# A change to a kernel

A Trainium2 kernel in raw Bass for eight cores. Each change is traced through the code before it is run; then its result is given, and at the end why.

## The inputs

From the reference program:

~~~python
D_MODEL = 1024
BATCH = 8
SEQ = 2048
DEPTH = 1
DEC_BATCH = 128
DEC_SEQ = 8
PAST_LEN = 16384
PAGE_SIZE = 128
D_CONV = D_MODEL
CONV_WIDTH = 3
POOL_WINDOWS = (2, 4, 8, 16)
N_POOL_GROUPS = len(POOL_WINDOWS)
D_POOL = D_MODEL
POOL_GROUP = D_POOL // N_POOL_GROUPS
POOL_BUF = max(POOL_WINDOWS) - 1
D_FF = 4 * D_MODEL
D_IN_ALL = 3 * D_CONV + D_POOL + 2 * D_MODEL
EPS = 1e-6
kernel_name = "gated_conv_pool_hybrid_step"
def setup_inputs(seed: int = 0) -> dict:
    key = jax.random.key(seed)
    ks = jax.random.split(key, 16)
    n = jax.random.normal
    f32 = jnp.float32
    return {
        "x_prompt": n(ks[0], (BATCH, SEQ, D_MODEL), f32),
        "x_sample": n(ks[1], (DEC_BATCH, DEC_SEQ, D_MODEL), f32),
        "state_conv": n(ks[2], (DEPTH, DEC_BATCH, CONV_WIDTH - 1, D_CONV), f32),
        "state_pool": n(ks[3], (DEPTH, DEC_BATCH, POOL_BUF, D_POOL), f32),
        "g_pre_mix": 1.0 + 0.05 * n(ks[4], (DEPTH, D_MODEL), f32),
        "w_in": n(ks[5], (DEPTH, D_MODEL, D_IN_ALL), f32) * D_MODEL ** -0.5,
        "b_gate": 0.1 * n(ks[6], (DEPTH, 2 * D_MODEL), f32),
        "w_conv": n(ks[7], (DEPTH, CONV_WIDTH, D_CONV), f32) * CONV_WIDTH ** -0.5,
        "w_out_conv": n(ks[8], (DEPTH, D_CONV, D_MODEL), f32) * D_CONV ** -0.5,
        "w_pool_group": n(ks[9], (DEPTH, N_POOL_GROUPS, POOL_GROUP, POOL_GROUP), f32) * POOL_GROUP ** -0.5,
        "pool_scale": 1.0 + 0.05 * n(ks[10], (DEPTH, D_POOL), f32),
        "w_o": n(ks[11], (DEPTH, D_MODEL, D_MODEL), f32) * D_MODEL ** -0.5,
        "g_post_mix": 1.0 + 0.05 * n(ks[12], (DEPTH, D_MODEL), f32),
        "g_pre_mlp": 1.0 + 0.05 * n(ks[13], (DEPTH, D_MODEL), f32),
        "w_up": n(ks[14], (DEPTH, D_MODEL, D_FF), f32) * D_MODEL ** -0.5,
        "w_down": n(ks[15], (DEPTH, D_FF, D_MODEL), f32) * D_FF ** -0.5,
        "g_post_mlp": 1.0 + 0.05 * n(jax.random.fold_in(key, 99), (DEPTH, D_MODEL), f32),
    }
~~~

## The kernel

This version passes the check below. Parts that the changes do not touch are left out, as marked.

~~~python
import numpy as np
from contextlib import ExitStack
import concourse.bass as bass
import concourse.mybir as mybir
from concourse.bass_utils import run_bass_kernel_spmd
F32 = mybir.dt.float32
BF16 = mybir.dt.bfloat16
ALU = mybir.AluOpType
AF = mybir.ActivationFunctionType
SZ = {F32: 4, BF16: 2}
D = 1024
KC = 8
# ... lines 13 to 25 left out
O_SPT = O_T + 24832
O_M = O_SPT + 7680
O_S = O_M + 18432
AR_BYTES = 210112
NCH = 33
O_W = 138432
LOW = 8
O_WPG = O_W + NCH * 2048
SLOT = {}
# ... lines 35 to 48 left out
def mix_no(m, tg):
    return 2 * m + tg if tg < 2 else 16 + 3 * m + (tg - 2)
def tile_group(i):
    return i // 4
def program_order():
# ... lines 54 to 71 left out
    s.append(("xtr", 0))
# ... lines 73 to 75 left out
    s.append(("xtr", 1))
    s.append(("cbanks", ((0, 0),)))
    tiles(0, 0)
    s.append(("xtr", 2))
    tiles(0, 1)
    tiles(1, 0)
    s.append(("xnorm", 3))
    tiles(1, 1)
    tiles(0, 2)
    tiles(1, 2)
    s.append(("xtr", 3))
    tiles(2, 0, 1, 2)
    s.append(("cmm", 0, 0, 384, 512, (0, 1, 2)))
    s.append(("xnorm", 4))
    s.append(("cew_a", 0, 0))
    s.append(("cbanks", ((1, 0),)))
    s.append(("cmm", 1, 0, 0, 512, (0,)))
    s.append(("xtr", 4))
    s.append(("cmm", 1, 0, 0, 512, (1, 2)))
    s.append(("cew_b", 0, 0))
    s.append(("xnorm", 5))
    s.append(("xnorm", 6))
    s.append(("cbanks", ((0, 1),)))
    s.append(("cmm", 0, 1, 0, 128, (0, 1, 2)))
    s.append(("xtr", 5))
# ... lines 101 to 106 stand in the diff
    s.append(("cmm", 0, 1, 256, 384, (0, 1, 2)))
    s.append(("xtr", 7))
    s.append(("cmm", 0, 1, 384, 512, (0, 1, 2)))
    weights(*[("a", 0, j, c) for j in range(4, 8) for c in range(3)])
    s.append(("wpg",))
    s.append(("cew_a", 1, 0))
    s.append(("cew_b", 1, 0))
    s.append(("cew_a", 0, 1))
    s.append(("cew_b", 0, 1))
    def conv(j, tg):
        s.append(("cbanks", ((j, tg),)))
        s.append(("cmm", j, tg, 0, TGS[tg][1], (0, 1, 2)))
        s.append(("cew_a", j, tg))
        s.append(("cew_b", j, tg))
    conv(1, 1)
    weights(("u", 0, 0), ("m", 0, 0))
    conv(2, 0)
    conv(2, 1)
    ahead = {0: [("u", 0, 1)], 2: [("m", 0, 1)], 4: [("m", 0, 2), ("u", 0, 2)], 6: [("m", 0, 3)], 8: [("m", 0, 4)]}
    for n, (j, tg) in enumerate((j, tg) for j in range(3, 8) for tg in (0, 1)):
        weights(*ahead.get(n, ()))
        if n < 9:
            s.append(("xnorm", 8 + n))
# ... lines 130 to 143 stand in the diff
    ahead = {(1, 0): [("m", 0, 5)], (2, 0): [("m", 0, 6), ("m", 0, 7)], (3, 0): [("a", 1, 0)],
             (4, 0): [("a", 1, 1), ("a", 1, 2)], (5, 0): [("a", 1, 3)], (6, 0): [("a", 1, 4)], (7, 0): [("o", 0)]}
    for m in range(8):
        for tg in HTG[0]:
            weights(*ahead.get((m, tg), ()))
# ... lines 149 to 154 stand in the diff
        for tg in HTG[1]:
            weights(*ahead.get((j, tg), ()))
            conv(j, tg)
            if tg == 2 and j > 0:
                s.append(("second", j - 1))
            elif tg == 3:
                s.append(("mixout", j))
                s.append(("first", j))
    weights(("u", 1, 2))
    for j in range(2):
        for tg in HTG[1]:
            s.append(("u", j, tg))
            if (j, tg) == (0, 3):
                s.append(("second", 7))
    ahead = {(0, 2): [("m", 1, 3)], (1, 2): [("m", 1, 4)], (2, 2): [("u", 1, 3), ("m", 1, 5)], (3, 2): [("m", 1, 6)],
             (4, 2): [("m", 1, 7)]}
    for m in range(8):
        for tg in HTG[1]:
            weights(*ahead.get((m, tg), ()))
            if (m, tg) == (6, 2):
                s.append(("upload", 0, 0))
            s.append(("m", m, tg))
            if m < 6:
                s.append(("u", m + 2, tg))
            if (m, tg) == (5, 4):
                s.append(("states",))
                for t in (8, 9, 10, 11, 12, 16):
                    s.append(("xr", t))
# ... lines 183 to 186 left out
    for n, i in enumerate(range(8, NT)):
        if n == 1:
            s.append(("upload", 0, 1))
        if n == 0:
            for t in (13, 14, 15):
                s.append(("xr", t))
# ... lines 193 to 286 left out
        self.wait = {}
# ... lines 288 to 290 left out
    def take(self, key, after, hold=False):
# ... lines 292 to 307 left out
def plan_banks(order):
    B = Banks()
    for u in order:
        kind, a = u[0], u[1:]
# ... lines 312 to 314 left out
        elif kind == "xtr":
            B.take(("xtr", a[0]), (("evT", a[0]),))
            B.end(("xtr", a[0]))
# ... lines 318 to 326 left out
        elif kind == "m":
            for c, end in enumerate(("sig", "sig", "mA", "mB")):
                B.take(("m",) + a + (c,), ((end, mix_no(*a), c) if c < 2 else (end, mix_no(*a)),))
# ... lines 330 to 384 left out
def prod(xs):
    r = 1
    for x in xs:
        r *= int(x)
    return r
class Events:
# ... lines 391 to 401 left out
    def tick(self, engine, *event):
        return self.up(engine + "_done", 1, event)
    def land(self, buffer, *event):
        return self.up("dma_" + buffer, 16, event)
    def at(self, *event):
        name, value = self.known[event] if self.known is not None else ("pe_done", 1)
        return self.sem(name), value
# ... lines 409 to 412 left out
    def wait_ge(self, sem, value):
        if self.seen.get(sem.name, 0) < value:
            self.seen[sem.name] = value
            self.eng.wait_ge(sem, value)
def view(t, boff, dt, shape):
    n = prod(shape)
    e0 = boff // 2
    ap = t[:, e0:e0 + n * SZ[dt] // 2]
    if dt != BF16:
        ap = ap.bitcast(dt)
    if len(shape) == 2:
        ap = ap.rearrange("p (a b) -> p a b", b=shape[1])
    elif len(shape) == 3:
        ap = ap.rearrange("p (a b c) -> p a b c", b=shape[1], c=shape[2])
    return ap
def write_program(nc, known):
    def din(name, shape):
        return nc.dram_tensor(name, list(shape), F32, kind="ExternalInput").ap()
    def dout(name, shape):
        return nc.dram_tensor(name, list(shape), F32, kind="ExternalOutput").ap()
    x_p = din("x_p", [NP, D])
    x_s = din("x_s", [128, D])
# ... lines 435 to 440 stand in the diff
    w_a = din("w_a", [8, 128, 3, 1024])
    w_u = din("w_u", [4, 128, 2, 1024])
    w_m = din("w_m", [8, 128, 3, 1024])
    w_pg = din("w_pg", [128, 2048])
    w_o = din("w_o", [2, 128, 4096])
    w_up3 = din("w_up3", [8, 128, 3072])
    w_up1 = din("w_up1", [8, 128, 1024])
    w_dn = din("w_dn", [4, 4, 128, 2048])
    y_p = dout("y_p", [NP, D])
    y_s = dout("y_s", [128, D])
    ncp = dout("ncp", [128, KC * 2])
    npp = dout("npp", [128, KC * 15])
    ncs = dout("ncs", [128, KC * 32])
    nps = dout("nps", [128, KC * 240])
    x1_d = nc.dram_tensor("x1_d", [NT, 128, D], F32, kind="Internal").ap()
    def x_rows(i):
        return x_p[i * 128:(i + 1) * 128, :] if i < 16 else x_s[:, :]
    def y_rows(i):
        return y_p[i * 128:(i + 1) * 128, :] if i < 16 else y_s[:, :]
    def to_all(v):
        return bass.AP(v.tensor, 0, [[0, 128], [1, D]])
    stack = ExitStack()
    with stack:
# ... lines 464 to 473 left out
        EV = Events(nc, stack, known)
        at, tick, land = EV.at, EV.tick, EV.land
        ORDER = program_order()
        BANK = plan_banks(ORDER)
        def arv(off, dt, shape):
            return view(AR, off, dt, shape)
# ... lines 480 to 484 left out
        def h_tile(i):
            h = 0 if i < 8 else 1
            l = i * 128 - HBASE[h]
            return HH[h][:, :, l:l + 128]
        ApT = arv(O_A, BF16, [KC, 1152])
        mgT = arv(O_M, BF16, [KC, 1152])
# ... lines 491 to 493 left out
            return CS[:, col:col + n]
        stat_col = {}
        def stat(*key):
            if key not in stat_col:
                stat_col[key] = len(stat_col) % NSTAT
            return STAT[:, stat_col[key]:stat_col[key] + 1]
        for u in ORDER:
            if u[0] == "xnorm":
                stat("x", u[1])
            elif u[0] == "first":
                stat("mix", u[1])
            elif u[0] == "second":
                stat("x1", u[1])
            elif u[0] == "d3" and u[1] == 1:
                stat("y", 16)
            elif u[0] == "d5":
                for i in range(4):
                    stat("y", 8 * u[1] + i)
                    stat("r", u[1], i)
            elif u[0] == "d6":
                for i in range(4):
                    stat("l", u[1], i)
        def bank(*key):
# ... lines 517 to 529 stand in the diff
        USX = [arv(O_T + 14528 + i * 1472, F32, [16, 23]) for i in range(2)]
        TMPC = arv(O_T + 17472, F32, [16])
        PB = arv(O_T + 17536, F32, [527])
        QB = arv(O_T + 19648, F32, [527])
        PSX = arv(O_T + 21760, F32, [16, 23])
        QSX = arv(O_T + 23232, F32, [16, 23])
        SPT = arv(O_SPT, F32, [KC, 240])
        IDF = arv(O_T + 9504, F32, [128])
        o = O_S + 5376
        GPM = arv(o + 16384, F32, [D])
        GPL = arv(o + 20480, F32, [D])
        XR = [[o + i * 4096 for i in range(3)],
# ... lines 542 to 547 stand in the diff
            return arv(MT[i // 8 if i < 16 else 1][i % 2], dt, [D])
        def hn_slot(i):
            return i % 5 if i < 8 else i % 4
        def hn(i):
            return arv(HN[0 if i < 8 else 1][hn_slot(i)], BF16, [D])
        def conv_w(h, j, c):
            off = SLOT[("a", 0, j, c)] if h == 0 else SLOT[("a", 1, j)] + c
            return arv(O_W + off * 2048, BF16, [KC, 128])
        def w_chunk(key, c):
            return arv(O_W + (SLOT[key] + c) * 2048, BF16, [KC, 128])
        def w_out(nh):
            return arv(O_W + SLOT[("o", nh)] * 2048, BF16, [KC, 512])
        def w_rows(key):
            if key[0] == "a":
                return (w_a[key[2]][:, key[3]:key[3] + 1, :], 1) if key[1] == 0 else (w_a[key[2]], 3)
            if key[0] == "u":
                return w_u[key[2]], 2
            if key[0] == "m":
                return w_m[key[2]], 3
            return w_o[key[1]], 4
        W0, W1, W2, W3 = (144576 + i * 16384 for i in range(4))
        O_Y = 100352
        LAY = [
# ... lines 571 to 581 left out
        GPO = arv(0, F32, [D])
        XL = (4096, 8192, 12288, 43008, 47104, 75776, 79872, 38912,
              8192, 43008, 47104, 75776, 79872, 34816, 38912, 67584, 4096)
        SMT = arv(12288, F32, [D])
        SA = arv(133120, BF16, [32, 128])
        JUNK = arv(141312, BF16, [D])
# ... lines 588 to 607 left out
        def y_at(u, n=1):
            return arv(O_Y + u * 1024, BF16, [n * 512])
        def xl_at(i):
            return arv(XL[i], F32, [D])
        def t1v(half, i, side=None):
            off = LAY[half]["t1"][i]
            return arv(off, F32, [D]) if side is None else arv(off + side * 2048, F32, [512])
        def cr2v(half, i):
            return arv(LAY[half]["cr2"][i], F32, [512])
        def cl2v(half, i):
            return arv(LAY[half]["cl2"][i], F32, [512])
        def z_buffer(j, tg):
            return ZX if (half_of(tg), j) == (0, 2) else Z[j % 2]
        u_prompt = [u[1:] for u in ORDER if u[0] == "u" and TGS[u[2]][2] == "p"]
        u_place = {ju: n for n, ju in enumerate(u_prompt)}
        def uc_buffer(j, tg):
            return UC[u_place[j, tg] % 3]
        def tensor_program(e):
            w = Waiter(e)
            def bank_free(*key):
                for event in BANK.wait[key]:
                    w.wait_ge(*at(*event))
# ... lines 630 to 636 stand in the diff
                    w.wait_ge(*at("w", ("a", 0, j, c) if h == 0 else ("a", 1, j)))
                    wt = conv_w(h, j, c)
                    for k in range(KC):
                        mm = e.matmul(bank("conv", j, tg, c)[:, lo:hi], wt[:, k, :], hk(k, c0 + lo, c0 + hi),
                                      start=(k == 0), stop=(k == KC - 1))
                    mm.then_inc(*tick("pe", "conv", conv_no(j, tg), c))
            def pool_product(j, tg):
                h, (c0, n, kind) = half_of(tg), TGS[tg]
                bank_free("u", j, tg)
                w.wait_ge(*at("w", ("u", h, j // 2)))
                wt = w_chunk(("u", h, j // 2), j % 2)
                for k in range(KC):
                    mm = e.matmul(bank("u", j, tg)[:, 0:n], wt[:, k, :], hk(k, c0, c0 + n),
                                  start=(k == 0), stop=(k == KC - 1))
                mm.then_inc(*tick("pe", "u", j, tg))
            def mix_products(m, tg):
                h, (c0, n, kind) = half_of(tg), TGS[tg]
                l0, g = c0 - HBASE[half_of(tg)], m // 2
                q = mix_no(m, tg)
                w.wait_ge(*at("w", ("m", h, m)))
                for b, c in ((0, 1), (1, 2)):
                    bank_free("m", m, tg, b)
# ... lines 659 to 674 left out
                mm.then_inc(*tick("pe", "Bp", q))
            def out_product(i):
                l = i * 128 - HBASE[0 if i < 8 else 1]
                w.wait_ge(*at("merge", mix_no(7, tile_group(i))))
# ... lines 679 to 861 left out
            for u in ORDER:
# ... lines 863 to 869 left out
                elif kind == "xtr":
                    turned = bank("xtr", a[0]).bitcast(BF16)
                    bank_free("xtr", a[0])
                    w.wait_ge(*at("xn", a[0]))
                    for k in range(KC):
                        tr = e.transpose(turned[:, k * 128:(k + 1) * 128],
                                         XN[a[0] % 3][:, k * 128:(k + 1) * 128], IDB[:, :])
# ... lines 877 to 905 left out
        def scalar_program(e):
            w = Waiter(e)
            def square_sum(junk, x, ss, *event):
                e.activation(junk, x, AF.Square, accum_out=ss).then_inc(*tick("act", "sq", *event))
                w.wait_ge(*at("sq", *event))
                e.activation(ss, ss, AF.Sqrt, bias=cs(C_EPS), scale=1.0 / D).then_inc(*tick("act", "root", *event))
            def conv(j, tg, part):
# ... lines 913 to 932 left out
                if part == "a":
                    if tg == 2 and j == 0:
                        w.wait_ge(*at("merge", mix_no(7, 1)))
# ... lines 936 to 979 left out
            def gates(m, tg):
                n, q = TGS[tg][1], mix_no(m, tg)
# ... lines 982 to 1026 left out
                    e.activation(ubuf(half, "t", n), bank("b", half, n),
                                 AF.Relu).then_inc(*tick("act", "c21", half, n))
            def up_c12(half, b):
                for f in range(2):
                    n = 2 * b + f
                    x = ubuf(half, "c", n)
                    w.wait_ge(*at("c12", half, n))
                    e.activation(x, x, AF.Relu).then_inc(*tick("act", "rl", half, n))
                    w.wait_ge(*at("rl", half, n))
                    if (half, n) == (0, 4):
                        w.wait_ge(*at("x1_out", 13))
                    elif (half, n) == (0, 8):
                        w.wait_ge(*at("x1_out", 11))
                        w.wait_ge(*at("x1_out", 12))
                    elif (half, n) == (0, 13):
                        w.wait_ge(*at("turned", 13))
                        w.wait_ge(*at("turned", 16))
                    e.activation(act_at(n, 2), x, AF.Square).then_inc(*tick("act", "rq2", half, n))
            e.dma_start(out=CS[:, 0:64], in_=consts).then_inc(*land("const", "const"))
            for u in ORDER:
                kind, a = u[0], u[1:]
                if kind == "setup":
                    w.wait_ge(*at("eps"))
# ... lines 1050 to 1059 stand in the diff
                    pool(*a)
                elif kind == "m":
                    gates(*a)
                elif kind == "first":
                    i = a[0]
                    if i == 8:
                        w.wait_ge(*at("merge", mix_no(7, 3)))
                    if i > 1:
                        w.wait_ge(*at("x1", i - 2))
                    w.wait_ge(*at("mix", i, 1))
                    square_sum(mt(i, BF16), pair("o", i), stat("mix", i), "mix", i)
                elif kind == "second":
                    i = a[0]
                    turns = 5 if i < 8 else 4
                    if i - turns >= (0 if i < 8 else 8):
                        w.wait_ge(*at("turned", i - turns))
                    w.wait_ge(*at("x1", i))
                    if i == 8:
                        w.wait_ge(*at("nps_out"))
                    square_sum(hn(i), xr(i), stat("x1", i), "x1", i)
                elif kind == "new":
                    up_new(*a)
                elif kind == "fin" and a[2] == 2:
# ... lines 1083 to 1109 left out
                elif kind == "d3":
# ... lines 1111 to 1118 left out
                    if half == 1:
# ... lines 1120 to 1122 left out
                        square_sum(JUNK, SMT, stat("y", 16), "y", 16)
                elif kind == "d5":
                    half = a[0]
                    for i in range(4):
# ... lines 1127 to 1130 left out
                        square_sum(JUNK, t1v(half, i), stat("y", t), "y", t)
                        w.wait_ge(*at("C22", half, i))
                        e.activation(JUNK[:, HF[0]], cr2v(half, i), AF.Square,
                                     accum_out=stat("r", half, i)).then_inc(*tick("act", "sq_r", half, i))
                elif kind == "d6":
                    half = a[0]
                    for i in range(4):
                        s1 = stat("l", half, i)
# ... lines 1139 to 1144 left out
                        e.activation(s1, s1, AF.Sqrt, bias=stat("r", half, i),
                                     scale=1.0 / D).then_inc(*tick("act", "root_l", half, i))
            w.wait_ge(*at("yl", 15, 1))
            e.dma_start(out=y_rows(15)[:, HF[1]], in_=cr2v(1, 3)).then_inc(*land("yl1_last", "out_r", 15))
        def vector_program(e):
            w = Waiter(e)
            def reciprocal(ss, root, *event):
                w.wait_ge(*at(root, *event))
                e.reciprocal(ss, ss).then_inc(*tick("dve", "rstd", *event))
                w.wait_ge(*at("rstd", *event))
            def conv(j, tg, part):
# ... lines 1156 to 1175 left out
                if part == "a":
                    w.wait_ge(*at("conv", no, 1))
                    w.wait_ge(*at("xv", no))
                    e.tensor_tensor(z(2, 2 + nn), flat(bank("conv", j, tg, 1)), flat(xv),
                                    ALU.mult).then_inc(*tick("dve", "z", no))
# ... lines 1181 to 1184 left out
                e.scalar_tensor_tensor(flat(tcv), z(1, 1 + nn), cs(C_WC + 8 + j), flat(tcv), ALU.mult,
                                       ALU.add).then_inc(*tick("dve", "cv1", no))
                w.wait_ge(*at("cv1", no))
                e.scalar_tensor_tensor(flat(tcv), z(2, 2 + nn), cs(C_WC + 16 + j), flat(tcv), ALU.mult,
# ... lines 1189 to 1191 left out
                e.tensor_tensor(out, flat(bank("conv", j, tg, 2)), flat(tcv),
                                ALU.mult).then_inc(*tick("dve", "Ap", no))
            def pool(j, tg):
# ... lines 1195 to 1220 left out
                else:
# ... lines 1222 to 1238 left out
                    e.scalar_tensor_tensor(out, sl(uc, 15, end), -float(win), sl(total, 15, end), ALU.mult,
                                           ALU.add).then_inc(*tick("dve", *done))
                if tg == 0:
# ... lines 1242 to 1244 left out
                    else:
                        nf = win - 1
                        w.wait_ge(*at("late"))
                        e.tensor_tensor(TMPC[:, 0:nf], total[:, 15:15 + nf], FAC[:, g, 0:nf],
                                        ALU.mult).then_inc(*tick("dve", "first_sums", j))
                        w.wait_ge(*at("first_sums", j))
                        e.scalar_tensor_tensor(plT[:, pj, 0:nf], uc[:, 15:15 + nf], -float(win), TMPC[:, 0:nf],
                                               ALU.mult, ALU.add).then_inc(*tick("dve", "pooled", j, tg))
            def merge(m, tg):
                h, (c0, n, kind), q = half_of(tg), TGS[tg], mix_no(m, tg)
# ... lines 1255 to 1258 left out
                e.tensor_tensor(s1, bank("m", m, tg, 2)[:, 0:n], s1, ALU.mult).then_inc(*tick("dve", "mA", q))
                w.wait_ge(*at("late"))
                w.wait_ge(*at("Bp", q))
                w.wait_ge(*at("sig", q, 1))
                e.scalar_tensor_tensor(s2, bank("m", m, tg, 3)[:, 0:n], cs(C_PS + m), s2, ALU.mult,
                                       ALU.mult).then_inc(*tick("dve", "mB", q))
# ... lines 1265 to 1306 left out
            def relu_square(x, n, half, q):
                e.scalar_tensor_tensor(act_at(n, q), x, 0.0, x, ALU.max, ALU.mult).then_inc(
# ... lines 1309 to 1335 left out
                             (("dn", half, 3, pc), ("D5", half, 3), ("b0", half, pc)), pc)
            def sums_b1(half):
                for pc in range(4):
                    after = (("dn", half, 3, pc),) if half == 0 else (("dn", 1, 3, pc), ("smp2", 3))
                    down_sum("b1", half, 1, 3, 1, after + (("b0", half, pc),), pc)
            def sums_b2(half):
                for pc in range(4):
                    down_sum("b2", half, 2, 2, 0, (("b0b", half, pc), ("D2", half, 3)), pc)
            def out_scale(x, t):
                ss = stat("y", t)
                reciprocal(ss, "root", "y", t)
                w.wait_ge(*at("gpo"))
                e.scalar_tensor_tensor(x, x, ss, GPO, ALU.mult, ALU.mult).then_inc(*tick("dve", "mlpn", t))
            for u in ORDER:
                kind, a = u[0], u[1:]
                if kind == "setup":
                    e.memset(cs(C_EPS), EPS).then_inc(*tick("dve", "eps"))
                    w.wait_ge(*at("ident"))
                    e.tensor_copy(IDB[:, :], IDF).then_inc(*tick("dve", "idb"))
                    for z in Z + [ZX]:
                        e.memset(z[:, 0:2], 0.0).then_inc(*tick("dve", "z_zero"))
                elif kind == "xnorm":
# ... lines 1358 to 1364 stand in the diff
                    w.wait_ge(*at("const"))
                    scale = bass.AP(CS, C_GM, [[72, 128], [1, KC], [0, 128]])
                    e.tensor_tensor(h_tile(i), bank("xtr", i).bitcast(BF16).rearrange("p (k t) -> p k t", t=128),
                                    scale, ALU.mult).then_inc(*tick("dve", "evT", i))
                elif kind in ("cew_a", "cew_b"):
                    conv(*a, kind[4])
                elif kind == "late_setup":
                    w.wait_ge(*at("iota"))
                    for g, win in enumerate(POOL_W):
                        e.tensor_scalar(FAC[:, g, :], FAC[:, 4, :], float(win), None, ALU.min).then_inc(
                            *tick("dve", "late"))
                        w.wait_ge(*at("const"))
                        e.tensor_scalar(cs(C_PS + 2 * g, 2), cs(C_PS + 2 * g, 2), 1.0 / win, None, ALU.mult).then_inc(
                            *tick("dve", "fac_min", g))
                        w.wait_ge(*at("fac_min", g))
                        e.reciprocal(FAC[:, g, :], FAC[:, g, :]).then_inc(*tick("dve", "fac_rec", g))
                        w.wait_ge(*at("fac_rec", g))
                        e.tensor_scalar(FAC[:, g, :], FAC[:, g, :], float(win), None, ALU.mult).then_inc(
                            *tick("dve", "late"))
                elif kind == "u":
                    pool(*a)
                elif kind == "m":
                    merge(*a)
                elif kind == "first":
                    i = a[0]
                    reciprocal(stat("mix", i), "root", "mix", i)
                    w.wait_ge(*at("gpm"))
                    e.scalar_tensor_tensor(mt(i, F32), pair("o", i), stat("mix", i), GPM, ALU.mult,
                                           ALU.mult).then_inc(*tick("dve", "mixn", i))
                    if i > 7:
                        w.wait_ge(*at("xr", i))
                        w.wait_ge(*at("mixn", i))
                        e.tensor_tensor(xr(i), mt(i, F32), xr(i), ALU.add).then_inc(*tick("dve", "x1", i))
                elif kind == "second":
                    i = a[0]
                    reciprocal(stat("x1", i), "root", "x1", i)
                    w.wait_ge(*at("gpl"))
                    e.scalar_tensor_tensor(hn(i), xr(i), stat("x1", i), GPL, ALU.mult,
                                           ALU.mult).then_inc(*tick("dve", "hn", i))
# ... lines 1404 to 1407 left out
                elif kind == "fin" and a[2] == 2:
                    half, b, part = a
                    for n in (2 * b, 2 * b + 1):
# ... lines 1411 to 1419 left out
                        e.tensor_tensor(act_at(n, 0), x, x, ALU.mult).then_inc(*tick("dve", "rq0", half, n))
# ... lines 1421 to 1482 left out
                elif kind == "d5":
                    half = a[0]
                    for i in range(4):
                        out_scale(t1v(half, i), 8 * half + i)
                        x, s0 = cr2v(half, i), stat("r", half, i)
# ... lines 1488 to 1491 left out
                        e.tensor_scalar(s0, s0, 1.0 / D, EPS, ALU.mult, ALU.add).then_inc(*tick("dve", "s0e", half, i))
                        w.wait_ge(*at("C22", half, i))
                        e.tensor_tensor(x, x, GPO[:, HF[1]], ALU.mult).then_inc(*tick("dve", "gp1", half, i))
                elif kind == "d6":
                    half = a[0]
                    for i in range(4):
                        t, s1 = 8 * half + 4 + i, stat("l", half, i)
                        w.wait_ge(*at("D4", half, i))
                        w.wait_ge(*at("sq_l", half, i))
                        e.tensor_tensor(cl2v(half, i), bank("db", half, i), GPO[:, HF[0]],
                                        ALU.mult).then_inc(*tick("dve", "gp0", half, i))
# ... lines 1503 to 1506 left out
                        for side, x in ((0, cl2v(half, i)), (1, cr2v(half, i))):
                            e.scalar_tensor_tensor(x, x, s1, xl_at(t)[:, HF[side]], ALU.mult,
                                                   ALU.add).then_inc(*tick("dve", "yl", t, side))
        def gpsimd_program(e):
            w = Waiter(e)
            def load_block(key):
# ... lines 1513 to 1531 left out
                elif key == ("m", 0, 5):
                    w.wait_ge(*at("Bp", mix_no(0, 1)))
                    w.wait_ge(*at("u", 1, 1))
                elif key == ("m", 0, 6):
                    w.wait_ge(*at("Bp", mix_no(0, 1)))
                    w.wait_ge(*at("u", 3, 1))
                elif key == ("m", 0, 7):
                    w.wait_ge(*at("u", 3, 1))
                    w.wait_ge(*at("Bp", mix_no(1, 1)))
                elif key == ("a", 1, 0):
                    w.wait_ge(*at("Bp", mix_no(2, 1)))
                elif key == ("a", 1, 1):
                    w.wait_ge(*at("u", 5, 1))
                elif key == ("a", 1, 2):
                    w.wait_ge(*at("Bp", mix_no(3, 1)))
                elif key == ("a", 1, 3):
                    w.wait_ge(*at("Bp", mix_no(4, 1)))
                elif key == ("a", 1, 4):
                    w.wait_ge(*at("u", 7, 1))
                elif key == ("o", 0):
                    w.wait_ge(*at("Bp", mix_no(6, 1)))
                elif key == ("o", 1):
                    w.wait_ge(*at("Bp", mix_no(7, 1)))
# ... lines 1555 to 1568 left out
                elif key == ("m", 1, 4):
                    w.wait_ge(*at("Bp", mix_no(0, 4)))
                elif key == ("u", 1, 3):
                    w.wait_ge(*at("Bp", mix_no(1, 4)))
                elif key == ("m", 1, 5):
                    w.wait_ge(*at("u", 3, 4))
                elif key in (("m", 1, 6), ("m", 1, 7)):
                    w.wait_ge(*at("Bp", mix_no(key[2] - 4, 4)))
                    w.wait_ge(*at("u", 5, 4))
                off = O_W + SLOT[key] * 2048
                n_ = [n, 1024] if len(rows.shape) == 3 else [n * 1024]
                e.dma_start(out=arv(off, BF16, n_), in_=rows).then_inc(*land("w%d" % SLOT[key], "w", key))
            def load_up(half, b):
                if half == 0 and b == 0:
                    w.wait_ge(*at("Bp", mix_no(5, 4)))
                elif half == 0 and b < 3:
                    w.wait_ge(*at("Bp", mix_no(7, 4)))
# ... lines 1586 to 1595 left out
                e.dma_start(out=arv(LAY[half]["raw"][b % 3], BF16, [3072]), in_=w_up3[b]).then_inc(
                    *land("ur%d" % (b % 3), "up3", half, b))
# ... lines 1598 to 1601 left out
                e.dma_start(out=arv(LAY[half]["a22"][b % 4], BF16, [1024]), in_=w_up1[b]).then_inc(
                    *land("ua%d" % (b % 4), "up1", half, b))
            def load_down(half, q, pc):
# ... lines 1605 to 1638 left out
                e.dma_start(out=bq(half, q, 4 * pc, 4), in_=w_dn[q, pc]).then_inc(
                    *land("dn%d_%d" % (q, pc), "dn", half, q, pc))
# ... lines 1641 to 1644 left out
            for u in ORDER:
# ... lines 1646 to 1655 left out
                elif kind == "wpg":
                    e.dma_start(out=WPG[:, :, :, :], in_=w_pg).then_inc(*land("wpg", "wpg"))
                elif kind == "first" and a[0] < 8:
                    i = a[0]
                    w.wait_ge(*at("xr", i))
                    w.wait_ge(*at("mixn", i))
                    e.tensor_tensor(xr(i), mt(i, F32), xr(i), ALU.add).then_inc(*tick("pool", "x1", i))
# ... lines 1663 to 1666 left out
                elif kind == "fin" and a[2] == 4:
                    half, b, part = a
                    for n in (2 * b, 2 * b + 1):
# ... lines 1670 to 1677 left out
                        e.tensor_tensor(act_at(n, 1), t, t, ALU.mult).then_inc(*tick("pool", "rq1", half, n))
                elif kind == "upsmp":
# ... lines 1680 to 1684 left out
                    e.tensor_tensor(SA[:, 4 * b:4 * b + 4, :], t, t, ALU.mult).then_inc(*tick("pool", "sqs", b))
                elif kind == "d3" and a[0] == 1:
                    out_add(SMT, 16)
                elif kind == "d5":
                    for i in range(4):
                        out_add(t1v(a[0], i), 8 * a[0] + i)
        def sync_program(e):
            w = Waiter(e)
            def load_x1(*tiles):
                for t in tiles:
                    w.wait_ge(*at("x1_out", t))
                    if t < 3:
                        w.wait_ge(*at("M3", 0, 15))
                    elif t in (3, 4, 5, 6):
                        w.wait_ge(*at("D3", 0, 3))
                    elif t == 7:
                        w.wait_ge(*at("D6", 0, 3))
                    elif t == 16:
                        w.wait_ge(*at("y", 0))
                    elif t == 8:
                        w.wait_ge(*at("y", 1))
                    elif t < 13:
                        w.wait_ge(*at("D3", 1, 3))
                    else:
                        w.wait_ge(*at("D6", 1, 3))
# ... lines 1710 to 1716 stand in the diff
                elif i == 8:
                    w.wait_ge(*at("turned", 5))
                    w.wait_ge(*at("turned", 6))
                elif i == 9:
                    w.wait_ge(*at("turned", 3))
                    w.wait_ge(*at("turned", 7))
                elif i < 13:
                    w.wait_ge(*at("pooled", 7, 4))
                    w.wait_ge(*at("nps_out"))
                elif i < 16:
                    w.wait_ge(*at("Bp", mix_no(7, 4)))
                else:
                    w.wait_ge(*at("pooled", 7, 4))
                e.dma_start(out=xr(i), in_=x_rows(i)).then_inc(*land("xr%d" % (i % 9), "xr", i))
            for u in ORDER:
                kind, a = u[0], u[1:]
                if kind == "xload":
                    i = a[0]
                    if i == 4:
# ... lines 1736 to 1751 stand in the diff
                    load_xr(a[0])
                elif kind == "second":
                    i = a[0]
                    w.wait_ge(*at("x1", i))
                    e.dma_start(out=x1_d[i, :, :], in_=xr(i)).then_inc(*land("x1s%d" % (i % 6), "x1_out", i))
                    if i + 3 < 8:
                        load_xr(i + 3)
                    w.wait_ge(*at("Bp", mix_no(7, 1 if i < 8 else 4)))
                    w.wait_ge(*at("hn", i))
                    e.dma_start_transpose(out=h_tile(i), in_=hn(i)).then_inc(*land("ts%d" % (i % 6), "turned", i))
                elif kind == "states":
                    w.wait_ge(*at("z_last", 7, 3))
                    e.dma_start(out=ncp, in_=ZO[:, :, :]).then_inc(*land("so0", "ncp_out"))
                    w.wait_ge(*at("u_last", 7, 3))
                    e.dma_start(out=npp, in_=UO[:, :, :]).then_inc(*land("so1", "npp_out"))
                    w.wait_ge(*at("z_last", 7, 4))
                    e.dma_start(out=ncs, in_=SCT[:, :, :]).then_inc(*land("so2", "ncs_out"))
                    w.wait_ge(*at("u_last", 7, 4))
                    e.dma_start(out=nps, in_=SPT[:, :, :]).then_inc(*land("so3", "nps_out"))
                elif kind == "d0":
                    if a[0] == 0:
                        w.wait_ge(*at("M3", 0, 15))
                        e.dma_start(out=GPO, in_=to_all(g_post_mlp)).then_inc(*land("gpo", "gpo"))
# ... lines 1775 to 1777 left out
                elif kind == "d3" and a[0] == 1:
                    w.wait_ge(*at("y", 16))
                    e.dma_start(out=y_rows(16), in_=SMT).then_inc(*land("y16", "out", 16))
                elif kind == "d4":
                    load_x1(*((3, 4, 5, 6) if a[0] == 0 else (9, 10, 11, 12)))
                elif kind == "d5":
                    load_x1(*((7,) if a[0] == 0 else (13, 14, 15)))
                    for i in range(4):
                        t = 8 * a[0] + i
                        w.wait_ge(*at("y", t))
                        e.dma_start(out=y_rows(t), in_=t1v(a[0], i)).then_inc(*land("y%d" % i, "out", t))
                elif kind == "d6":
                    for i in range(4):
                        t = 8 * a[0] + 4 + i
                        w.wait_ge(*at("yl", t, 0))
                        e.dma_start(out=y_rows(t)[:, HF[0]], in_=cl2v(a[0], i)).then_inc(*land("yl0_%d" % i, "out_l", t))
                        if t < 15:
                            w.wait_ge(*at("yl", t, 1))
                            e.dma_start(out=y_rows(t)[:, HF[1]], in_=cr2v(a[0], i)).then_inc(
                                *land("yl1_%d" % i, "out_r", t))
# ... lines 1798 to 1807 left out
        vector_program(nc.vector)
        gpsimd_program(nc.gpsimd)
        sync_program(nc.sync)
        return EV.value
def build_program():
    counts = write_program(bass.Bass("TRN2", target_bir_lowering=False), None)
    nc = bass.Bass("TRN2", target_bir_lowering=False)
    write_program(nc, counts)
    return nc
_NC_CACHE = {}
def kernel(**inputs):
    f = lambda a: np.ascontiguousarray(np.asarray(a, dtype=np.float32))
    x_prompt = f(inputs["x_prompt"])
    x_sample = f(inputs["x_sample"])
    state_conv = f(inputs["state_conv"])[0]
    state_pool = f(inputs["state_pool"])[0]
    col = lambda v: f(v).reshape(-1, 128).T
    w_in = f(inputs["w_in"]).reshape(KC, 128, 6, 8, 128)
    cols = lambda s: w_in[:, :, s].transpose(2, 1, 0, 3)
    xv_, b_, c_, u_, gc_, gp_ = (cols(s) for s in range(6))
    oc_ = f(inputs["w_out_conv"]).reshape(KC, 128, 8, 128).transpose(2, 1, 0, 3)
    wide = lambda w, n: f(w).reshape(-1, KC, 128, n, 512)
    up_ = f(inputs["w_up"]).reshape(2, 4, 128, 8, 2, 2, 128).transpose(3, 2, 5, 0, 4, 1, 6).reshape(8, 128, 4, 1024)
# ... lines 1831 to 1836 stand in the diff
        "w_a": f(np.stack([xv_, c_, b_], axis=2)).reshape(8, 128, 3, 1024),
        "w_u": f(u_.reshape(4, 2, 128, KC, 128).transpose(0, 2, 1, 3, 4)).reshape(4, 128, 2, 1024),
        "w_m": f(np.stack([oc_, gc_, gp_], axis=2)).reshape(8, 128, 3, 1024),
        "w_pg": f(f(inputs["w_pool_group"]).reshape(4, 2, 128, 256).transpose(2, 0, 1, 3)).reshape(128, 2048),
        "w_o": f(wide(inputs["w_o"], 2).transpose(0, 3, 2, 1, 4)).reshape(2, 128, 4096),
        "w_up3": f(up_[:, :, :3]).reshape(8, 128, 3072),
        "w_up1": f(up_[:, :, 3]).reshape(8, 128, 1024),
        "w_dn": f(f(inputs["w_down"]).reshape(4, 4, 2, 128, 2, 512).transpose(2, 4, 0, 3, 1, 5)).reshape(4, 4, 128, 2048),
    }
    in_maps = []
    for c in range(NCORES):
        m = dict(shared)
        m["x_p"] = x_prompt[c]
        m["x_s"] = x_sample[16 * c:16 * (c + 1)].reshape(128, D)
        m["st_conv"] = f(state_conv[16 * c:16 * (c + 1)].reshape(32, KC, 128).transpose(2, 1, 0))
        m["st_pool"] = f(state_pool[16 * c:16 * (c + 1)].reshape(240, KC, 128).transpose(2, 1, 0))
        in_maps.append(m)
    if "nc" not in _NC_CACHE:
        _NC_CACHE["nc"] = build_program()
    nc = _NC_CACHE["nc"]
    res = run_bass_kernel_spmd(nc, in_maps, core_ids=list(range(NCORES)))
    R = res.results
    back = lambda a, n: np.asarray(a).reshape(128, KC, n).transpose(2, 1, 0).reshape(n, D)
    y_prompt = np.stack([R[c]["y_p"] for c in range(NCORES)], axis=0)
    y_sample = np.concatenate([R[c]["y_s"].reshape(16, 8, D) for c in range(NCORES)], axis=0)
    ncp = np.stack([back(R[c]["ncp"], 2) for c in range(NCORES)], axis=0)[None]
    npp = np.stack([back(R[c]["npp"], 15) for c in range(NCORES)], axis=0)[None]
    ncs = np.concatenate([back(R[c]["ncs"], 32).reshape(16, 2, D) for c in range(NCORES)], axis=0)[None]
    nps = np.concatenate([back(R[c]["nps"], 240).reshape(16, 15, D) for c in range(NCORES)], axis=0)[None]
    return tuple(np.ascontiguousarray(a, dtype=np.float32) for a in (y_prompt, y_sample, ncp, npp, ncs, nps))
~~~

## The check

Each version is built for the chip and then run in the instruction-level simulator with its race detector on. The run must end, and the outputs must be finite and agree with the reference within bounds. A version can fail by a data race, a semaphore race, a deadlock, NaN or inf, wrong values, a read of memory that it has not written, or a refusal by the build. The simulator fills memory that was never written with NaN and refuses most reads of bytes that still belong to an earlier tile.

## Change 1, to the kernel above

~~~diff
--- before.py
+++ after.py
@@ -101,6 +101,7 @@
     s.append(("cmm", 0, 1, 128, 256, (0, 1, 2)))
     s.append(("xnorm", 7))
     weights(*[("a", 0, 3, c) for c in range(3)])
+    s.append(("gin",))
     for i in range(8, 11):
         s.append(("xload", i))
     s.append(("xtr", 6))
@@ -130,14 +131,10 @@
             if 11 + n < NT:
                 s.append(("xload", 11 + n))
         conv(j, tg)
-        if n > 0:
-            s.append(("xtr", 7 + n))
         if n == 1:
             s.append(("late_setup",))
     weights(("u", 0, 3))
     s.append(("b0_loads",))
-    for i in range(3):
-        s.append(("xr", i))
     for j in range(2):
         for tg in HTG[0]:
             s.append(("u", j, tg))
@@ -149,6 +146,12 @@
             s.append(("m", m, tg))
             if m < 6:
                 s.append(("u", m + 2, tg))
+            if 2 * m + tg < 9:
+                s.append(("xturn", 8 + 2 * m + tg))
+            elif 2 * m + tg == 9:
+                s.append(("row_loads",))
+                for i in range(3):
+                    s.append(("xr", i))
     ahead = {(0, 2): [("o", 1)], (1, 2): [("a", 1, 5)], (2, 2): [("a", 1, 6)], (3, 2): [("a", 1, 7)],
              (4, 2): [("u", 1, 0)], (5, 2): [("m", 1, 0), ("u", 1, 1)], (6, 2): [("m", 1, 1)], (7, 2): [("m", 1, 2)]}
     for j in range(8):
@@ -435,6 +438,7 @@
     st_conv = din("st_conv", [128, KC, 32])
     st_pool = din("st_pool", [128, KC, 240])
     consts = din("consts", [128, 64])
+    g_pre_mix = din("g_pre_mix", [D])
     g_post_mix = din("g_post_mix", [D])
     g_pre_mlp = din("g_pre_mlp", [D])
     g_post_mlp = din("g_post_mlp", [D])
@@ -517,13 +521,17 @@
             return PS[:, BANK.of[key], :]
         def pair(*key):
             return bass.AP(PS, BANK.of[key] * 512, [[4096, 128], [1, D]])
-        XS = [arv(O_M + i * 4096, F32, [D]) for i in range(11)]
+        XS = [arv(O_M + i * 4096, F32, [D]) for i in range(10)]
         Z = [arv(O_T + i * 4112, F32, [1028]) for i in range(2)]
         ZX = arv(O_SPT, F32, [1028])
         ZSX = [arv(O_T + 8224 + i * 640, F32, [16, 10]) for i in range(2)]
         XV = [arv(O_T + 9504 + i * 2048, F32, [512]) for i in range(2)]
         TCV = [arv(O_T + 13600 + i * 2048, F32, [512]) for i in range(2)]
         XN = [arv(O_T + 17696 + i * 2048, BF16, [D]) for i in range(3)]
+        XT = [arv(off, BF16, [D]) for off in [O_M + 28672 + i * 2048 for i in range(6)] +
+              [O_M + 24576, O_M + 26624, O_S + 5376 + 32768]]
+        XT_AFTER = (7, 7, 8, 8, 9, 9, 7, 7, 7)
+        GIN = arv(O_M + 40960, F32, [D])
         UC = [arv(O_T + i * 2112, F32, [527]) for i in range(3)]
         S1 = [arv(O_T + 6336 + i * 2048, F32, [512]) for i in range(2)]
         S2 = [arv(O_T + 10432 + i * 2048, F32, [512]) for i in range(2)]
@@ -542,6 +550,8 @@
               [143360, 147456, 76992, 81088, 85184, 55296, 38912, 47104, 63488]]
         MT = [[o + 12288, O_S], [68800, O_S]]
         HN = [[o + 24576 + i * 2048 for i in range(5)], [89280, 91328, 72896, 74944]]
+        def xs(i):
+            return XS[i if i < 10 else (i - 10) % 6]
         def xr(i):
             return arv(XR[0][i % 3] if i < 8 else XR[1][i - 8], F32, [D])
         def mt(i, dt):
@@ -630,7 +640,7 @@
             def conv_products(j, tg, lo, hi, blocks):
                 h, c0 = half_of(tg), TGS[tg][0]
                 for i in range((c0 + lo) // 128, (c0 + hi + 127) // 128):
-                    w.wait_ge(*at("evT", i))
+                    w.wait_ge(*at("evT" if i < 8 else "x_turned", i))
                 for c in blocks:
                     if lo == 0:
                         bank_free("conv", j, tg, c)
@@ -1050,10 +1060,12 @@
                     e.activation(STAT[:, 63:64], cs(C_EPS), AF.Sqrt).then_inc(*tick("act", "root_table"))
                 elif kind == "xnorm":
                     i = a[0]
-                    if i > 2:
+                    if 2 < i < 8:
                         w.wait_ge(*at("tr", i - 3))
+                    elif i > 7:
+                        w.wait_ge(*at("xn", XT_AFTER[i - 8]))
                     w.wait_ge(*at("x", i))
-                    square_sum(XN[i % 3], XS[i % 11], stat("x", i), "x", i)
+                    square_sum(XN[i % 3] if i < 8 else XT[i - 8], xs(i), stat("x", i), "x", i)
                 elif kind in ("cew_a", "cew_b"):
                     conv(*a, kind[4])
                 elif kind == "u":
@@ -1358,7 +1370,12 @@
                     i = a[0]
                     ss = stat("x", i)
                     reciprocal(ss, "root", "x", i)
-                    e.tensor_scalar(XN[i % 3], XS[i % 11], ss, None, ALU.mult).then_inc(*tick("dve", "xn", i))
+                    if i < 8:
+                        e.tensor_scalar(XN[i % 3], xs(i), ss, None, ALU.mult).then_inc(*tick("dve", "xn", i))
+                    else:
+                        w.wait_ge(*at("gin"))
+                        e.scalar_tensor_tensor(XT[i - 8], xs(i), ss, GIN, ALU.mult,
+                                               ALU.mult).then_inc(*tick("dve", "xn", i))
                 elif kind == "xtr":
                     i = a[0]
                     w.wait_ge(*at("tr", i))
@@ -1710,7 +1727,8 @@
                     e.dma_start(out=xl_at(t), in_=x1_d[t, :, :]).then_inc(*land("xl%d" % (t % 8 if t < 16 else 8), "xl", t))
             def load_xr(i):
                 if i < 3:
-                    w.wait_ge(*at("xn", 16))
+                    for t in ((14, 15, 8), (8, 9, 10), (10, 11, 12))[i]:
+                        w.wait_ge(*at("x_turned", t))
                 elif i < 8:
                     w.wait_ge(*at("x1_out", i - 3))
                     w.wait_ge(*at("hn", i - 3))
@@ -1736,16 +1754,30 @@
                         w.wait_ge(*at("w", ("a", 0, 0, 1)))
                     elif i == 8:
                         w.wait_ge(*at("w", ("a", 0, 3, 0)))
-                    elif i > 10:
-                        w.wait_ge(*at("xn", i - 11))
-                    e.dma_start(out=XS[i % 11], in_=x_rows(i)).then_inc(*land("x%d" % (i % 11), "x", i))
+                    elif i > 9:
+                        w.wait_ge(*at("xn", i - 10 if i < 16 else 10))
+                    e.dma_start(out=xs(i), in_=x_rows(i)).then_inc(
+                        *land("x%d" % (i if i < 10 else (i - 10) % 6), "x", i))
+                elif kind == "gin":
+                    w.wait_ge(*at("x", 7))
+                    e.dma_start(out=GIN, in_=to_all(g_pre_mix)).then_inc(*land("gin", "gin"))
+                elif kind == "xturn":
+                    i = a[0]
+                    if i == 8:
+                        w.wait_ge(*at("Bp", mix_no(0, 0)))
+                    w.wait_ge(*at("xn", i))
+                    e.dma_start_transpose(out=h_tile(i), in_=XT[i - 8]).then_inc(
+                        *land("tx%d" % i, "x_turned", i))
                 elif kind == "late_setup":
                     e.dma_start(out=SCT[:, :, :], in_=st_conv).then_inc(*land("stc", "stc"))
                 elif kind == "b0_loads":
                     w.wait_ge(*at("cv2", conv_no(2, 1)))
                     w.wait_ge(*at("z_last", 2, 1))
                     e.dma_start(out=SPT[:, :, :], in_=st_pool).then_inc(*land("stp", "stp"))
-                    w.wait_ge(*at("xn", 10))
+                elif kind == "row_loads":
+                    for i in (12, 13):
+                        w.wait_ge(*at("x_turned", i))
+                    w.wait_ge(*at("xn", 16))
                     e.dma_start(out=GPM, in_=to_all(g_post_mix)).then_inc(*land("gpm", "gpm"))
                     e.dma_start(out=GPL, in_=to_all(g_pre_mlp)).then_inc(*land("gpl", "gpl"))
                 elif kind == "xr":
@@ -1831,6 +1863,7 @@
     shared = {
         "consts": f(np.concatenate([col(inputs["b_gate"]), f(inputs["w_conv"]).reshape(3, 8, 128).transpose(2, 0, 1).reshape(128, 24),
                                     col(inputs["pool_scale"]), col(inputs["g_pre_mix"]), col(inputs["g_pre_mlp"])], axis=1)),
+        "g_pre_mix": f(inputs["g_pre_mix"]).reshape(D),
         "g_post_mix": f(inputs["g_post_mix"]).reshape(D),
         "g_pre_mlp": f(inputs["g_pre_mlp"]).reshape(D),
         "g_post_mlp": f(inputs["g_post_mlp"]).reshape(D),
~~~

### Trace

1. Hunks in diff order.
 - Program order: adds `gin` before `xload` 8 to 10. Removes `xtr` 8 to 16 from the conv loop. Moves `xr` 0 to 2 out of `b0_loads`. Adds `xturn` 8 to 16 and `row_loads` in the half-0 mix loop.
 - New DRAM input `g_pre_mix`, [1024].
 - Buffers: `XS` goes from 11 to 10 tiles; new `XT` (9 bf16 rows), `XT_AFTER`, `GIN`; helper `xs(i)`.
 - Tensor: conv waits `x_turned` instead of `evT` for i >= 8.
 - Scalar and vector `xnorm`: output to `XT` for i >= 8, gain applied by row.
 - Sync: waits in `load_xr`, `xload` slots and semaphores, `gin`, `xturn`, `row_loads`.
 - Host: `g_pre_mix` in `shared`.

2. Byte map relative to O_M. `O_S = O_M + 18432`, so `o = O_S + 5376` is 23808.
 - XS[k] is 4096k to 4096k+4096; XS[9] ends at 40960. GIN is 40960 to 45056, exactly the old XS[10].
 - XT[0..5] run from 28672 to 40960 in 2048 steps (tiles 8 to 13). XT[6] is 24576, XT[7] is 26624 (tiles 14, 15). XT[8] is 56576 to 58624 (tile 16).
 - XR slots: 23808, 27904, 32000, ending at 36096. MT[0][0]: 36096 to 40192. GPM: 40192 to 44288. GPL: 44288 to 48384. HN slot 4: 48384 + 8192 = 56576, the same bytes as XT[8].

3. XS reuse. `xs(10)` is XS[0], `xs(15)` is XS[5], `xs(16)` is XS[0] again. The load waits `at("xn", i - 10 if i < 16 else 10)`: 10 waits xn 0, 15 waits xn 5, 16 waits xn 10. Each xn follows the Square read through `root`, so both readers are done. Semaphore x0 takes 16, 32, 48, and each next load follows an xn that followed the previous landing, so no wait is met by a mixed increment. Order: `xnorm` 10 stands at n = 2 and `xload` 16 at n = 5, so there is no cycle.

4. Does an XT write hit an XS tile still being read? XT[0] and XT[1] lie in XS[7]; ACT waits xn 7. XT[2] and XT[3] lie in XS[8], wait xn 8. XT[4] and XT[5] lie in XS[9], wait xn 9. XT[6] and XT[7] lie in XS[6], wait xn 7, which follows xn 6 in `dve_done`. XS[6] to XS[9] are never reloaded, since `xs` folds modulo 6. DVE's later write to XT follows `root`, hence ACT's junk write. Closed by `XT_AFTER`.

5. XT[8] waits only xn 7. What else holds 56576 to 58624 at n = 8? XS never reached there. The base of O_M and the SLOT table are left out; if O_M + 45056 is O_W, as the old XS end suggests, these bytes fall in the low weight slots 5 and 6. Those must be free by then. `xnorm` 16 comes in ACT order after the half-0 conv units through (6, 1), whose ACT work consumes PE products, so early weight blocks are finished. The printed m and later-a loads name `Bp` and `u` as what they replace, which fits upper slots. The deciding table is not printed; nothing printed contradicts it.

6. HN slot 4 against XT[8] at the other end. hn(4) is first written at `second` 4, after mixout 4. PE must have run conv(0, 4), which waits `x_turned` 16, before out-products that late. Ordered through PE.

7. GIN. The sync queue loads it after `x` 7; at that point nothing else has the bytes between XS[9] and 45056 now that XS[10] is gone. DVE waits `at("gin")` before reading. `scalar_tensor_tensor` with F32 SBUF inputs, a [P, 1] scalar and bf16 SBUF output is a form already used for `hn`. `to_all` broadcasts D elements, and the host supplies [D]. `x` 7's load stands in a part left out, but tiles 8 to 10 come just after `gin`, so 7 precedes it. Its value equals `C_GM` by channel, so half 1 gets the same gain.

8. `xturn`: `dma_start_transpose(out=h_tile(i), in_=XT[i - 8])` after xn i. Layout: out[p, k, t] from in[t, 128k + p], as `hn` to `h_tile`, and as `second` 8 and up already do for half 1. Source dtype bf16. The Trainium skill (DMA page) requires HWDGE, a 2-byte dtype and an SBUF destination; all hold. Its warning is about two transposing streams in flight; both `xturn` and `second` issue from sync, one stream.

9. Trips: (m, tg) = (0, 0) gives tile 8 and waits `Bp` 0; (2, 0) gives 12; (4, 0) gives 16; (4, 1) gives `row_loads` and `xr` 0 to 2. Can sync block PE? PE reaches Bp(0, 0) needing half-0 weights (gpsimd queue), late constants and pool results, none issued after `xturn` 8 on sync. `SPT` is loaded in the earlier `b0_loads`. No cycle.

10. Readers of half-1 hT. conv_products waits `x_turned` for each of its tiles when i >= 8. conv(0, 2) covers 8 to 11, conv(0, 3) 12 to 15, conv(0, 4) 16. Half-1 pool products follow these on PE. Was HH[1] free? The old `evT` wrote it earlier still; half 1 is the only reader. The old transposes left PE together with their banks and `tr` events; `xnorm` now waits `tr` only for 2 < i < 8, and `xtr` 0 to 7 remain.

11. XR overwrites. XR 0 (23808 to 27904) meets XS[5], XT[6], XT[7]: waits 14, 15, and xn 16 from `row_loads` covers XS[5]. XR 1 (27904 to 32000) meets XT[7], XT[0], XT[1], i.e. 15, 8, 9: waits 8, 9, 10, and 15 was already waited on this queue. XR 2 (32000 to 36096) meets XT[1], XT[2], XT[3], i.e. 9, 10, 11: waits 10, 11, 12, and 9 is already seen. All closed.

12. GPM meets XT[5] (tile 13) and GIN; GPL meets GIN's tail. `row_loads` waits x_turned 12, 13 and xn 16, GIN's last reader. MT[0][0] (36096 to 40192) meets XT[3] to XT[5], tiles 11 to 13, without its own wait: `first` 0 waits `mix` 0, whose PE product comes after conv(0, 3), which waited 12 to 15, and conv(0, 2), which waited 11. Ordered.

13. mgT is 0 to 18432, over XS[0] to XS[4]. Now tile 16 sits in XS[0], where merge(0, 0) writes. xn 16 precedes conv(7, 0) on DVE, whose `cv1` wait needs a higher `dve_done`, so the read is complete.

14. Semaphores: ten new (`gin`, tx8 to tx16), one x semaphore fewer; each tx counts one DMA, so none is shared. The named DMA semaphores are well under 256, the count on the core, of which some are reserved.

15. No printed line gives a fault. The riskiest access is XT[8] over bytes whose early owner is in the omitted slot table; the next is MT[0][0] over XT, closed by `at("evT" if i < 8 else "x_turned", i)`. The XR, GPM and GIN overlaps are each matched by exact tile waits. The forecast is a pass, with the slot table and left-out waits as the remaining risk.

Verdict before the run: it passes the check (chance of passing: 82 in 100).

### Result

The version passed the check. It also gave the right result on a Trainium2 chip.

## Why change 1 passed

A near version failed with a semaphore race:

~~~text
SemaphoreRace: SP (I-9797) waits for semaphore $129 dma_tx0 >= 32, which can be met by SP (I-9783) (incremented it to 16), SP (I-9788) (incremented it to 32) and also by SP (I-9788) (incremented it to 32), SP (I-9794) (incremented it to 48): on hardware the wait may pass after either.
~~~

From that version to this one:

~~~diff
--- before.py
+++ after.py
@@ -1768,5 +1768,5 @@
                     w.wait_ge(*at("xn", i))
                     e.dma_start_transpose(out=h_tile(i), in_=XT[i - 8]).then_inc(
-                        *land("tx%d" % (i % 3), "x_turned", i))
+                        *land("tx%d" % i, "x_turned", i))
                 elif kind == "late_setup":
                     e.dma_start(out=SCT[:, :, :], in_=st_conv).then_inc(*land("stc", "stc"))
~~~

The likeliest place to break was the count behind `x_turned`. Sync issues nine transposes, tiles 8 to 16, and does not wait for one to land before issuing the next. `conv_products`, `load_xr` and `row_loads` then wait on individual tiles.

The line that keeps this right is `*land("tx%d" % i, "x_turned", i))`. Each semaphore counts one DMA, so its 16 can only mean that tile has landed.

The near version used `"tx%d" % (i % 3)`, which put tiles 9, 12 and 15 on `dma_tx0` with targets 16, 32 and 48. The message names three SP increments of it (I-9783, I-9788, I-9794) and a wait for 32. They are tiles 9, 12 and 15, the only ones with `i % 3` equal to 0, and the wait is the `x_turned` 12 of `row_loads`, the first wait of sync on tile 12, which follows all three there. Engine completions of tile 15 could fill the count while tile 12, or even tile 9, is unfinished.

The rule is in the message and on the Trainium skill's DMA page: a wait for the earlier of two DMAs in flight cannot rely on a semaphore that they share, because each one's engines post their increments independently. The near version was not run on a chip.

The reused x semaphores are safe: `w.wait_ge(*at("xn", i - 10 if i < 16 else 10))` lets a load start only after the previous one on its semaphore landed and was consumed.

The trace in hindsight. Step 1 misdescribes one move: `xr` 0 to 2 were units of their own after `b0_loads`, and what left `b0_loads` itself are the `GPM` and `GPL` loads, now in `row_loads`. Step 14 decided it: "each tx counts one DMA, so none is shared" is what the near version lacked. It gave this one clause and step 15 ranked XT[8] and MT[0][0] as riskier, so the danger of sharing among transposes in flight was never followed. Step 3 made the matching argument for the x semaphores.

Step 5 rested on the omitted slot table and a guessed base, step 7 on the omitted load of tile 7, step 10 on the omitted place of `HH`, and step 14's "well under 256" on names partly left out. The result settles that the build accepted the semaphores and that the simulator saw no race on those bytes. The correct chip run shows no harm there, without proving every order.

To carry over. When a change issues several DMAs without waiting between them and later waits on individual ones, check that each DMA in flight has its own semaphore, or that every increment that a wait does not count is ordered after that wait or after the increments that it counts.
